# A change to a kernel

A Trainium2 kernel in raw Bass. Each change is traced through the code before it is run; then its result is given, and at the end why.

## The reference

~~~python
import math
import jax, jax.numpy as jnp
from jax import lax
import numpy as np
D_MODEL = 2048
BATCH = 1
SEQ = 256
DEPTH = 1
N_META = 16
MIX_WIDTH = D_MODEL
POOL_WIDTH = MIX_WIDTH // 2
CONV_WIDTH = MIX_WIDTH - POOL_WIDTH
POOL_WINDOWS = (2, 4, 8, 16)
N_POOL_GROUPS = len(POOL_WINDOWS)
POOL_GROUP_DIM = POOL_WIDTH // N_POOL_GROUPS
CONV_HEADS = 8
CONV_KSIZE = 31
IN_WIDTH = POOL_WIDTH + 2 * CONV_WIDTH
PEER_HEADS = 8
PEER_NKEYS = 128
PEER_EXPERTS = PEER_NKEYS * PEER_NKEYS
PEER_QDIM = 256
PEER_HALF = PEER_QDIM // 2
PEER_TOPK = 16
PEER_ROWS = 16
RMS_EPS = 1e-6
LN_EPS = 1e-5
kernel_name = "hymba_pool_conformer_peer_block"
def rms_norm(x, g):
    xf = x.astype(jnp.float32)
    y = xf * lax.rsqrt(jnp.mean(xf * xf, axis=-1, keepdims=True) + RMS_EPS)
    return (y * g.astype(jnp.float32)).astype(x.dtype)
def layer_norm(x, g, b):
    xf = x.astype(jnp.float32)
    mu = jnp.mean(xf, axis=-1, keepdims=True)
    xc = xf - mu
    var = jnp.mean(xc * xc, axis=-1, keepdims=True)
    y = xc * lax.rsqrt(var + LN_EPS) * g.astype(jnp.float32) + b.astype(jnp.float32)
    return y.astype(x.dtype)
def causal_multiscale_pool(xp):
    T = xp.shape[1]
    xf = xp.astype(jnp.float32)
    c0 = jnp.concatenate([jnp.zeros_like(xf[:, :1]), jnp.cumsum(xf, axis=1)], axis=1)
    t = jnp.arange(T, dtype=jnp.int32)
    win = jnp.array(POOL_WINDOWS, dtype=jnp.int32)
    lo = jnp.maximum(t[:, None] + 1 - win[None, :], 0)
    g_idx = jnp.arange(N_POOL_GROUPS, dtype=jnp.int32)[None, :]
    window_sum = c0[:, 1:] - c0[:, lo, g_idx]
    count = (t[:, None] + 1 - lo).astype(jnp.float32)
    mean = window_sum / count[None, :, :, None]
    return (mean - xf).astype(xp.dtype)
def causal_depthwise_conv(x, w, b):
    C = x.shape[-1]
    K = w.shape[0]
    y = lax.conv_general_dilated(
        x, w[:, None, :], window_strides=(1,), padding=[(K - 1, 0)],
        dimension_numbers=("NWC", "WIO", "NWC"), feature_group_count=C)
    return y + b
def peer_ffn(xn, wq, keys, down, up):
    B, T, D = xn.shape
    q = (xn @ wq).reshape(B, T, PEER_HEADS, 2, PEER_HALF)
    s = jnp.einsum("bthpd,hpnd->bthpn", q, keys).astype(jnp.float32)
    sv, si = lax.top_k(s, PEER_TOPK)
    cand_score = (sv[..., 0, :, None] + sv[..., 1, None, :]).reshape(B, T, PEER_HEADS, PEER_TOPK * PEER_TOPK)
    cand_idx = (si[..., 0, :, None] * PEER_NKEYS + si[..., 1, None, :]).reshape(B, T, PEER_HEADS, PEER_TOPK * PEER_TOPK)
    top_score, pos = lax.top_k(cand_score, PEER_TOPK)
    expert_idx = jnp.take_along_axis(cand_idx, pos, axis=-1)
    gate = jax.nn.softmax(top_score, axis=-1).astype(xn.dtype)
    R = B * T
    nb = R // PEER_ROWS
    def block(args):
        xb, ib, gb = args
        u = jnp.take(down, ib, axis=0)
        hidden = jnp.einsum("rd,rhkd->rhk", xb, u)
        act = gb * jax.nn.gelu(hidden, approximate=False)
        v = jnp.take(up, ib, axis=0)
        return jnp.einsum("rhk,rhkd->rd", act, v)
    out = lax.map(block, (xn.reshape(nb, PEER_ROWS, D),
                          expert_idx.reshape(nb, PEER_ROWS, PEER_HEADS, PEER_TOPK),
                          gate.reshape(nb, PEER_ROWS, PEER_HEADS, PEER_TOPK)))
    return out.reshape(B, T, D)
def setup_inputs(seed: int = 0) -> dict:
    key = jax.random.key(seed)
    ks = jax.random.split(key, 20)
    f32 = jnp.float32
    D, L = D_MODEL, DEPTH
    def nrm(k, shape, scale):
        return jax.random.normal(k, shape, f32) * scale
    return {
        "x": nrm(ks[0], (BATCH, SEQ, D), 1.0),
        "meta_tokens": nrm(ks[1], (N_META, D), 1.0),
        "mix_norm_g": 1.0 + nrm(ks[2], (L, D), 0.02),
        "w_in": nrm(ks[3], (L, D, IN_WIDTH), D ** -0.5),
        "pool_w": nrm(ks[4], (L, N_POOL_GROUPS, POOL_GROUP_DIM, POOL_GROUP_DIM), POOL_GROUP_DIM ** -0.5),
        "pool_scale": 1.0 + nrm(ks[5], (L, POOL_WIDTH), 0.02),
        "conv_dw_w": nrm(ks[6], (L, CONV_KSIZE, CONV_WIDTH), CONV_KSIZE ** -0.5),
        "conv_dw_b": nrm(ks[7], (L, CONV_WIDTH), 0.02),
        "conv_ln_g": 1.0 + nrm(ks[8], (L, CONV_WIDTH), 0.02),
        "conv_ln_b": nrm(ks[9], (L, CONV_WIDTH), 0.02),
        "conv_pw_w": nrm(ks[10], (L, CONV_WIDTH, CONV_WIDTH), CONV_WIDTH ** -0.5),
        "conv_pw_b": nrm(ks[11], (L, CONV_WIDTH), 0.02),
        "w_out": nrm(ks[12], (L, MIX_WIDTH, D), MIX_WIDTH ** -0.5),
        "ffn_norm_g": 1.0 + nrm(ks[13], (L, D), 0.02),
        "peer_wq": nrm(ks[14], (L, D, PEER_HEADS * PEER_QDIM), D ** -0.5),
        "peer_keys": nrm(ks[15], (L, PEER_HEADS, 2, PEER_NKEYS, PEER_HALF), PEER_HALF ** -0.5),
        "peer_down": nrm(ks[16], (L, PEER_EXPERTS, D), D ** -0.5),
        "peer_up": nrm(ks[17], (L, PEER_EXPERTS, D), 0.5),
        "final_norm_g": 1.0 + nrm(ks[18], (D,), 0.02),
    }
def reference(x, meta_tokens, mix_norm_g, w_in, pool_w, pool_scale, conv_dw_w, conv_dw_b,
              conv_ln_g, conv_ln_b, conv_pw_w, conv_pw_b, w_out, ffn_norm_g, peer_wq,
              peer_keys, peer_down, peer_up, final_norm_g):
    B = x.shape[0]
    meta = jnp.broadcast_to(meta_tokens[None].astype(x.dtype), (B, N_META, D_MODEL))
    h = jnp.concatenate([meta, x], axis=1)
    T = h.shape[1]
    for l in range(DEPTH):
        hn = rms_norm(h, mix_norm_g[l])
        proj = hn @ w_in[l]
        xp = proj[..., :POOL_WIDTH]
        xa = proj[..., POOL_WIDTH:POOL_WIDTH + CONV_WIDTH]
        xg = proj[..., POOL_WIDTH + CONV_WIDTH:]
        pooled = causal_multiscale_pool(xp.reshape(B, T, N_POOL_GROUPS, POOL_GROUP_DIM))
        ya = jnp.einsum("btgc,gcd->btgd", pooled, pool_w[l]).reshape(B, T, POOL_WIDTH) * pool_scale[l]
        glu = xa * jax.nn.sigmoid(xg)
        cv = causal_depthwise_conv(glu, conv_dw_w[l], conv_dw_b[l])
        cv = jax.nn.silu(layer_norm(cv, conv_ln_g[l], conv_ln_b[l]))
        yb = cv @ conv_pw_w[l] + conv_pw_b[l]
        h = h + jnp.concatenate([ya, yb], axis=-1) @ w_out[l]
        h = h + peer_ffn(rms_norm(h, ffn_norm_g[l]), peer_wq[l], peer_keys[l], peer_down[l], peer_up[l])
    h = rms_norm(h, final_norm_g)
    return h[:, N_META:]
_drawn_inputs = setup_inputs
def setup_inputs(seed=0):
    import zlib
    import numpy as np
    out = dict(_drawn_inputs(seed))
    spreads = {}
    factors = {}
    for name, (base, spread) in spreads.items():
        noise = np.random.default_rng([zlib.crc32(name.encode()), seed]).standard_normal(out[name].shape)
        drawn = base * np.exp(spread * noise) if base else spread * noise
        out[name] = __import__('jax').numpy.asarray(drawn.astype(out[name].dtype))
    for name, factor in factors.items():
        out[name] = (out[name] * factor).astype(out[name].dtype)
    return out
~~~

## The kernel

This version passes the check below. Parts that the changes do not touch are left out, as marked.

~~~python
from contextlib import ExitStack
import concourse.bass as bass
from concourse import mybir
P = 128
F32 = mybir.dt.float32
F32R = mybir.dt.float32r
BF16 = mybir.dt.bfloat16
U32 = mybir.dt.uint32
ALU = mybir.AluOpType
ACT = mybir.ActivationFunctionType
AX = mybir.AxisListType
D = 2048
KD = D // P
META, SEQ = 16, 256
T = META + SEQ
TT = SEQ // P
W = 1024
CT = W // P
TAPS = 31
PAD = TAPS - 1 - META
WINDOWS = (2, 4, 8, 16)
HEADS, TOPK, NKEYS = 8, 16, 128
SLOTS = HEADS * TOPK
RMS_EPS, LN_EPS = 1e-6, 1e-5
LOWEST = -3.4028235e38
CHUNK = 1024
# ... lines 27 to 30 left out
C_POOL = 2
C_OUT = 2 * KD
C_WQ = 2 * KD
FRONT = C_PROJ + C_PW + C_POOL + C_OUT + C_WQ
RAW = 4
PIECE = CHUNK // 2
SPLIT = 8
Q_PW = 2 * (C_PROJ - C_CONV)
Q_POOL = Q_PW + 2 * C_PW
Q_OUT = Q_POOL + 2 * C_POOL
Q_WQ = Q_OUT + 2 * C_OUT
Q_DOWN = Q_WQ + 2 * C_WQ
PIECES_WQ = 2 * C_WQ
UP0 = FRONT + 2 * NKEYS
HALF = NKEYS // 2
TOK = 4
# ... lines 47 to 49 left out
CONV_OPS = TAPS + 1
RANK_OPS = 32
# ... lines 52 to 57 stand in the diff
    spill_d = nc.dram_tensor("residual", (P, TT, D), F32, kind="Internal").ap()
    base = nc.sbuf_base + (-nc.sbuf_base) % 64
    top = [base]
    def at(name, shape, dt, offset):
        return nc.alloc_sbuf_tensor_at(name, shape, dt, offset=offset)
    def place(name, shape, dt):
        n = 2 if dt == BF16 else 4
        for s in shape[1:]:
            n *= s
        offset = top[0]
        top[0] += n + (-n) % 32
        return at(name, shape, dt, offset), offset
    gated, o_gated = place("gated", [P, NKEYS, SEQ], F32)
    raw, o_raw = place("raw", [P, RAW, CHUNK], F32)
    wh, _ = place("wh", [P, SPLIT, PIECE], F32R)
# ... lines 73 to 93 stand in the diff
    hn = early("hn", [P, KD, T], 0)
    glu = early("glu", [P, CT, PAD + T], 17408)
    cv = early("cv", [P, CT, SEQ], 26624)
# ... lines 97 to 102 stand in the diff
    pooled_l = early("pooled_l", [P, CT, SEQ], 65536, F32R)
    cv_sq = early("cv_sq", [P, CT, SEQ], 73728)
    act_cv = early("act_cv", [P, CT, SEQ], 90112)
    act_l = early("act_l", [P, CT, SEQ], 90112, F32R)
# ... lines 107 to 113 stand in the diff
    ones = early("ones", [P, P], 120320)
    junk = early("junk", [P, D], 120832)
    xn = early("xn", [P, TT, D], 0)
    keys = early("keys", [P, 2 * HEADS, NKEYS], 65536)
# ... lines 118 to 131 left out
    res2 = at("res2", [P, TT, D], F32, o_xl)
    fg = at("fg", [P, D], F32, o_xh)
    junk2 = at("junk2", [P, D], F32, o_xh + 8192)
    outb = at("outb", [P, TT, D], F32, o_raw)
    ctx = ExitStack()
    ps = ctx.enter_context(nc.psum_tensor("ps", [P, 8, 512], F32))
    def sem(name):
        return ctx.enter_context(nc.semaphore(name))
    s_hT = [sem(f"hT_loaded{g}") for g in range(4)]
    s_raw = [sem(f"raw_loaded{s}") for s in range(RAW)]
    s_vec, s_x, s_keys, s_fg, s_res2 = sem("vec_loaded"), sem("x_loaded"), sem("keys_loaded"), sem("fg_loaded"), sem("res2_loaded")
    s_spill, s_out = sem("residual_spilled"), sem("out_stored")
    ones_ready, iota_ready, pad_ready, ident_ready = sem("ones_ready"), sem("iota_ready"), sem("pad_ready"), sem("ident_ready")
    front_used, wh_ready, wl_ready, wq_low_ready, piece_used = (
        sem("front_used"), sem("wh_ready"), sem("wl_ready"), sem("wq_low_ready"), sem("piece_used"))
# ... lines 147 to 166 stand in the diff
    def loads(c):
        return 16 * (c // RAW + 1)
    def gated_tile(i):
        return gated[:, bass.ds(i, 1), :].rearrange("p a t -> p (a t)")
    def bcast(ap, count):
        return ap.rearrange("p (n o) -> p n o", o=1).broadcast_to((P, ap.shape[1], count))
    def raw_piece(q):
        c = C_CONV + q // 2
        return raw[:, c % RAW, q % 2 * PIECE:(q % 2 + 1) * PIECE]
    def low_piece(q):
# ... lines 177 to 188 stand in the diff
                sp.wait_ge(front_used, it * RAW + (u + 1 - RAW))
                sp.dma_start(raw[:, u, :], chunk(front_d, it * RAW + u)).then_inc(s_raw[u], 16)
        def after_split(c, it=0):
            q = 2 * (c - RAW - C_CONV) + 2
            sp.wait_ge(wl_ready, it * (2 * RAW) + (q if q <= Q_WQ else q - PIECES_WQ))
# ... lines 194 to 203 left out
        with sp.Fori(1, C_WQ // RAW) as it:
            for u in range(RAW):
                c = FRONT - C_WQ + u
                sp.wait_ge(wq_low_ready, it * (2 * RAW) + (2 * (u - RAW) + 2))
                sp.dma_start(raw[:, c % RAW, :], chunk(front_d, it * RAW + c)).then_inc(s_raw[c % RAW], 16)
        for u in range(RAW):
            sp.wait_ge(wq_low_ready, PIECES_WQ + 2 * (u - RAW) + 2)
            sp.dma_start(raw[:, (FRONT + u) % RAW, :], chunk(down_d, u)).then_inc(s_raw[(FRONT + u) % RAW], 16)
        for table, begin, skip in ((down_d, FRONT, 1), (up_d, UP0, 0)):
            with sp.Fori(skip, 2 * NKEYS // RAW) as it:
                for u in range(RAW):
                    after_split(begin + u + (RAW if skip else 0), it - 1 if skip else it)
# ... lines 216 to 224 stand in the diff
        nc.gpsimd.memset(glu[:, :, 0:PAD], 0.0).then_inc(pad_ready, 1)
        nc.gpsimd.iota(iota[:], [[1, P]], base=0, channel_multiplier=0,
# ... lines 227 to 232 stand in the diff
        step = 0
# ... lines 234 to 239 stand in the diff
                lo = 2 * span - 1
                nc.gpsimd.tensor_tensor(dst[:, tiles, lo:T], src[:, tiles, lo:T], src[:, tiles, lo - span:T - span],
                                        ALU.add).then_inc(pool_step, 1)
                step += 1
                pool.wait_ge(pool_step, step)
# ... lines 245 to 250 left out
            nc.gpsimd.tensor_tensor(pooled[:, tiles, :], dst[:, tiles, META:T], xp[:, tiles, META:T],
                                    ALU.subtract).then_inc(pooled_ready, 1)
        with pool.Fori(0, 2 * HEADS // 2) as it:
            for u in range(2):
                for part in range(4):
                    q = Q_WQ + 4 * u + part
                    pool.wait_ge(wh_ready, it * 8 + (q + 1))
# ... lines 258 to 277 stand in the diff
                if n % 2 == 0:
                    act.wait_ge(s_raw[c % RAW], it * 16 + loads(c))
                if n >= SPLIT:
                    act.wait_ge(piece_used, it * 8 + (n - SPLIT + 1))
                nc.scalar.activation(wh[:, n % SPLIT, :], raw_piece(n), ACT.Copy).then_inc(wh_ready, 1)
        for u in range(2):
# ... lines 284 to 293 stand in the diff
            act.wait_ge(piece_used, 4 * (n + 1))
            nc.scalar.activation(xp[:, n, :], ps[:, n % 4, 0:T], ACT.Copy).then_inc(xp_ready, 1)
# ... lines 296 to 299 left out
        nc.scalar.activation(cv_sq[:], cv[:], ACT.Square).then_inc(cvsq_ready, 1)
# ... lines 301 to 318 left out
        for m in range(CT):
# ... lines 320 to 323 left out
            if m % 2:
                g = m // 2
                act.wait_ge(pooled_ready, g + 1)
                nc.scalar.activation(pooled_h[:, 2 * g:2 * g + 2, :], pooled[:, 2 * g:2 * g + 2, :],
                                     ACT.Copy).then_inc(pooled_h_ready, 1)
        for m in range(CT):
            act.wait_ge(piece_used, Q_POOL + m // 2 + 1)
# ... lines 331 to 346 stand in the diff
            nc.scalar.activation(xh[:, k, :], ps[:, k % 8, 0:SEQ], ACT.Copy,
                                 scale=vec[:, V_FFN + k:V_FFN + k + 1]).then_inc(xh_ready, 1)
        def query(n, u):
            act.wait_ge(piece_used, n * 4 + (Q_WQ + 4))
            nc.scalar.activation(qT[:, u, :], ps[:, u, 0:SEQ], ACT.Copy).then_inc(q_ready, 1)
# ... lines 352 to 359 left out
        def gelu_into(out, i, u):
            act.wait_ge(piece_used, i * 4 + (Q_DOWN + 4))
            nc.scalar.activation(out, ps[:, u, 0:SEQ], ACT.Gelu).then_inc(gelu_ready, 1)
# ... lines 363 to 372 left out
        for r in range(2):
            nc.scalar.activation(slot_key[:, r, :], ps[:, 4 + r, 0:SEQ], ACT.Copy).then_inc(slot_ready, 1)
        nc.scalar.activation(slot_gate[:, 0, :], ps[:, 6, 0:SEQ], ACT.Copy).then_inc(slot_ready, 1)
        direct_tiles(ROUTE_TILE, HALF)
# ... lines 377 to 414 stand in the diff
                pe.wait_ge(s_raw[c % RAW], it * 32 + loads(c))
                for k in range(8):
                    kk = 8 * half + k
                    if first:
                        pe.wait_ge(hn_ready, kk + 1)
                    m = matmul(ps[:, u, 0:T], raw[:, c % RAW, k * P:(k + 1) * P], hn[:, kk, :],
                               start=(kk == 0), stop=(kk == KD - 1))
# ... lines 422 to 427 stand in the diff
                    pe.wait_ge(glu_ready, it * 2 + (u // 2 - 1))
                proj_tile(it, u)
        def split_products(out, weights, high_x, low_x, start, stop, swap=False):
            slot, cols = weights
            w_h, w_l = wh[:, slot, cols], wl[:, slot, cols]
            for a, b, begin, end in ((w_h, high_x, start, False), (w_h, low_x, False, False), (w_l, high_x, False, stop)):
                m = matmul(out, b, a, start=begin, stop=end) if swap else matmul(out, a, b, start=begin, stop=end)
            return m
        def piece_ready(q, it=0):
            if Q_WQ <= q < Q_DOWN:
                pe.wait_ge(wq_low_ready, it * 8 + (q - Q_WQ + 1))
            else:
                pe.wait_ge(wl_ready, it * 8 + (q + 1 - (PIECES_WQ if q >= Q_DOWN else 0)))
# ... lines 441 to 497 left out
        for half in range(2):
            for n in range(KD):
                k = (n + CT) % KD
                pe.wait_ge(yl_ready, n + 1 if half == 0 else KD)
                for w in range(2):
                    q = Q_OUT + 2 * (half * KD + n) + w
                    piece_ready(q)
                    for t in range(TT):
                        tok = slice(t * P, (t + 1) * P)
                        last = split_products(ps[:, 4 * (1 - half) + 2 * t + w, :], (q % SPLIT, slice(0, PIECE)),
                                              xh[:, k, tok], xl[:, k, tok], n == 0, n == KD - 1, swap=True)
                    last.then_inc(piece_used, 1)
        pe.wait_ge(ident_ready, 1)
        for k in range(KD):
# ... lines 512 to 518 stand in the diff
            if not (first and v < 2):
                pe.wait_ge(q_ready, it * 4 + (v - 1))
# ... lines 521 to 532 left out
        def scores(it, v, first=False):
            head, half = v // 2, v % 2
# ... lines 535 to 546 left out
        def queries(it, first=False):
# ... lines 548 to 556 left out
        def down_tile(it, u, first=False, steps=()):
# ... lines 558 to 593 left out
        with pe.Fori(PLAIN_TILES // 2 + 1, HALF // 2) as it:
            for u in range(2):
                down_tile(it, u, steps=[(it * 4 + (2 * u + v - 2 * PLAIN_TILES), v) for v in range(2)])
# ... lines 597 to 644 stand in the diff
                x = glu[:, bass.ds(c, 1), j:j + SEQ].rearrange("p a t -> p (a t)")
                w = vec[:, bass.ds(c * TAPS + (V_DW + j), 1)]
                if j in pieces:
                    low(pieces[j], 4)
                if j >= 2:
                    dve.wait_ge(tap_done, c * CONV_OPS + (j - 1))
# ... lines 651 to 668 left out
        mean = ps[:, 5:6, 0:SEQ].broadcast_to((P, CT, SEQ))
        v_.scalar_tensor_tensor(out=cv[:], in0=mean, scalar=-1.0 / W, in1=cv[:], op0=ALU.mult, op1=ALU.add).then_inc(xc_ready, 1)
# ... lines 671 to 684 left out
        for m in range(CT):
# ... lines 686 to 689 left out
            if m % 2:
                g = m // 2
                dve.wait_ge(pooled_h_ready, g + 1)
                v_.tensor_tensor(pooled_l[:, 2 * g:2 * g + 2, :], pooled[:, 2 * g:2 * g + 2, :],
                                 pooled_h[:, 2 * g:2 * g + 2, :].bitcast(F32), ALU.subtract).then_inc(pooled_l_ready, 1)
        for m in range(CT):
            dve.wait_ge(yh_ready, CT + m + 1)
            v_.scalar_tensor_tensor(out=xl[:, m, :], in0=ps[:, m % 4, 0:SEQ], scalar=vec[:, V_PS + m:V_PS + m + 1],
                                    in1=xh[:, m, :].bitcast(F32), op0=ALU.mult, op1=ALU.subtract).then_inc(yl_ready, 1)
        low(Q_OUT + 4, 4)
# ... lines 700 to 722 stand in the diff
                                    in1=xh[:, k, :].bitcast(F32), op0=ALU.mult, op1=ALU.subtract).then_inc(xl_ready, 1)
        done = [0]
# ... lines 725 to 729 left out
        def top16(values, indices, source, rest):
# ... lines 731 to 737 left out
                ranked(v_.max(values(t)[:, 8:16], rest(t)))
            for t in range(TT):
# ... lines 740 to 745 stand in the diff
            for t in range(TT):
                first = bcast(sv[:, t, h, 0, :], TOPK)
                second = sv[:, t, h, 1:2, :].broadcast_to((P, TOPK, TOPK))
# ... lines 749 to 751 left out
        dve.wait_ge(rank, RANK_OPS * HEADS)
        def down_low(it, u, parts=range(4)):
            for part in parts:
                low(Q_DOWN + 4 * u + part, 1, it)
# ... lines 756 to 759 left out
        flat = "p t h k -> p (t h k)"
# ... lines 761 to 771 stand in the diff
        tailed(v_.tensor_reduce(norm[:, 0, :], exp_, AX.X, ALU.add))
        down_low(1, 0)
# ... lines 774 to 801 left out
        def onehots(s, u, half, first=False):
            if not first:
                dve.wait_ge(g_done, s - 1)
            tok = bass.ds((s - (STEPS if half == 0 else 0)) * TOK, TOK)
            first_key, second_key = (slot_key[:, r:r + 1, tok] for r in range(2))
            v_.tensor_tensor(one_i[:, u], iota_tok[:, half * HALF:(half + 1) * HALF, :],
                             first_key.broadcast_to((P, HALF, TOK)), ALU.is_equal).then_inc(eq_ready, 1)
            v_.tensor_tensor(one_j[:, u], iota_tok[:], second_key.broadcast_to((P, P, TOK)), ALU.is_equal).then_inc(eq_ready, 1)
            dve.wait_ge(eq_ready, s * 2 + 2)
            v_.tensor_tensor(gate_i[:, u], one_i[:, u].rearrange("p (a i) t -> p a i t", a=1).broadcast_to((P, PARTS, HALF, TOK)),
                             slot_gate[:, :, tok].rearrange("p r (a t) -> p r a t", a=1).broadcast_to((P, PARTS, HALF, TOK)),
                             ALU.mult).then_inc(onehot_ready, 1)
        def take(s, u, half):
            dve.wait_ge(g_done, s + 1)
            dst = gated[:, half * HALF:(half + 1) * HALF, bass.ds((s - (STEPS if half == 0 else 0)) * TOK, TOK)]
            got = ps[:, 2 + u, 0:TOK * HALF].rearrange("p (t i) -> p i t", t=TOK)
            if half:
                v_.tensor_copy(dst, got).then_inc(g_read, 1)
            else:
                v_.tensor_tensor(dst, dst, got, ALU.mult).then_inc(g_read, 1)
        def meet(i, u):
            dve.wait_ge(gelu_ready, i + 1)
            v_.tensor_tensor(gated_tile(i), gated_tile(i), gelu[:, u, :], ALU.mult).then_inc(tile_ready, 1)
# ... lines 825 to 847 left out
        for u in range(2):
            down_low(HALF // 2, u)
            onehots(STEPS + u, u, 0)
            take(STEPS - 2 + u, u, 1)
# ... lines 852 to 892 stand in the diff
    import concourse.bacc as bacc
# ... lines 894 to 897 left out
    def stationary(w):
        rows, cols = w.shape
# ... lines 900 to 909 left out
    dw = a["conv_dw_w"][0].reshape(TAPS, CT, P).transpose(2, 1, 0).reshape(P, CT * TAPS)
    vec = np.concatenate([
        columns(a["mix_norm_g"][0], KD), columns(a["pool_scale"][0], CT), dw, columns(a["conv_dw_b"][0], CT),
        columns(a["conv_ln_g"][0], CT), columns(a["conv_ln_b"][0], CT), columns(a["conv_pw_b"][0], CT),
        columns(a["ffn_norm_g"][0], KD)], axis=1)
    arrays = {
        "hT": h.T.reshape(KD, P, T).transpose(1, 0, 2),
        "x": a["x"][0].reshape(TT, P, D).transpose(1, 0, 2),
        "front": front,
        "down": a["peer_down"][0].reshape(NKEYS, P, 2, 8, P).transpose(0, 2, 4, 3, 1).reshape(2 * NKEYS, P, CHUNK),
        "up": a["peer_up"][0].reshape(NKEYS, P, 2, CHUNK).transpose(0, 2, 1, 3).reshape(2 * NKEYS, P, CHUNK),
        "keys": a["peer_keys"][0].transpose(3, 0, 1, 2).reshape(P, 2 * HEADS, NKEYS),
        "vec": vec,
        "fg": np.broadcast_to(a["final_norm_g"], (P, D)),
    }
# ... lines 925 to 931 left out
~~~

## The check

Each version is built for the chip and then run in the instruction-level simulator with its race detector on. The run must end, and the outputs must be finite and agree with the reference within bounds. A version can fail by a data race, a semaphore race, a deadlock, NaN or inf, wrong values, a read of memory that it has not written, or a refusal by the build. The simulator fills memory that was never written with NaN and refuses most reads of bytes that still belong to an earlier tile.

## Change 1, to the kernel above

~~~diff
--- before.py
+++ after.py
@@ -52,6 +52,7 @@
 RANK_READ = (6, 16)
 TAIL_OPS = 19
 STEPS = SEQ // TOK
+WARM = 13
 V_MIX, V_PS, V_DW, V_DB, V_LG, V_LB, V_PB, V_FFN = 0, 16, 24, 272, 280, 288, 296, 304
 V_COLS = 320
 def bass_hymba_peer_block(nc, hT_d, x_d, front_d, down_d, up_d, keys_d, vec_d, fg_d, out_d):
@@ -73,21 +74,22 @@
     wl, _ = place("wl", [P, SPLIT, PIECE], F32R)
     xh, o_xh = place("xh", [P, KD, SEQ], F32R)
     xl, o_xl = place("xl", [P, KD, SEQ], F32R)
-    one_j, o_one = place("one_j", [P, 2, P, TOK], BF16)
-    one_i, _ = place("one_i", [P, 2, HALF, TOK], BF16)
+    one_j, _ = place("one_j", [P, 2, P, TOK], BF16)
+    one_i, o_one_i = place("one_i", [P, 2, HALF, TOK], BF16)
     gate_i, _ = place("gate_i", [P, 2, PARTS, HALF, TOK], BF16)
     gelu, o_gelu = place("gelu", [P, 2, SEQ], F32)
     slot_key, _ = place("slot_key", [P, 2, SEQ], BF16)
     slot_gate, _ = place("slot_gate", [P, PARTS, SEQ], BF16)
     small, _ = place("small", [P, 16], F32)
-    ident, _ = place("ident", [P, P], F32)
-    iota, _ = place("iota", [P, P], F32)
+    ah, o_ah = place("ah", [P, 2, SEQ], F32R)
+    al_0, _ = place("al_0", [P, SEQ], F32R)
     iota_tok, _ = place("iota_tok", [P, P, TOK], BF16)
     assert top[0] <= nc.sbuf_usable_end, (top[0], nc.sbuf_usable_end)
+    al = [al_0, at("al_1", [P, SEQ], F32R, o_one_i)]
+    ident = at("ident", [P, P], F32, o_ah)
+    iota = at("iota", [P, P], F32, o_ah + 4 * P)
     hnh = at("hnh", [P, KD, T], F32R, o_xh)
     hnl = at("hnl", [P, KD, T], F32R, o_xh + 4 * KD * T)
-    ah = at("ah", [P, 2, SEQ], F32R, o_one)
-    al = at("al", [P, 2, SEQ], F32R, o_one + 2048)
     gate_left = at("gate_left", [P, SEQ], F32, o_gelu)
     def early(name, shape, offset, dt=F32):
         return at(name, shape, dt, o_gated + offset)
@@ -97,6 +99,8 @@
     xp = early("xp", [P, CT, T], 34816)
     sum_a = early("sum_a", [P, CT, T], 43520)
     sum_b = early("sum_b", [P, CT, T], 52224)
+    squares = early("squares", [P, KD, T], 43520)
+    hT = early("hT", [P, KD, T], 65536)
     sig = early("sig", [P, 2, T], 60928)
     odd = early("odd", [P, SEQ], 63232)
     pooled = early("pooled", [P, CT, SEQ], 65536)
@@ -107,7 +111,6 @@
     act_h = early("act_h", [P, CT, SEQ], 0, F32R)
     pooled_h = early("pooled_h", [P, CT, SEQ], 8192, F32R)
     res = early("res", [P, TT, D], 98304)
-    sq = early("sq", [P, 2, T], 114688)
     rstd1 = early("rstd1", [P, T], 116864)
     rstd2 = early("rstd2", [P, SEQ], 118016)
     vec = early("vec", [P, V_COLS], 119040)
@@ -147,20 +150,24 @@
     hnh_ready, hnl_ready = sem("hnh_ready"), sem("hnl_ready")
     act_h_ready, act_l_ready, pooled_h_ready, pooled_l_ready = (
         sem("act_h_ready"), sem("act_l_ready"), sem("pooled_h_ready"), sem("pooled_l_ready"))
-    sq_ready, sq_used, var1, std1, rs1, hn_ready = sem("sq_ready"), sem("sq_used"), sem("var1"), sem("std1"), sem("rs1"), sem("hn_ready")
-    sig_ready, glu_ready, tap_done = sem("sig_ready"), sem("glu_ready"), sem("tap_done")
+    warm, half_ssq, table_ready = sem("warm"), sem("half_ssq"), sem("table_ready")
+    sq_ready, sq_added, ssq1, var1, std1, rs1, hn_ready = (
+        sem("sq_ready"), sem("sq_added"), sem("ssq1"), sem("var1"), sem("std1"), sem("rs1"), sem("hn_ready"))
+    gate_ready, value_ready, sig_ready, glu_ready, tap_done = (
+        sem("gate_ready"), sem("value_ready"), sem("sig_ready"), sem("glu_ready"), sem("tap_done"))
     mean_done, xc_ready, cvsq_ready, var_done = sem("mean_done"), sem("xc_ready"), sem("cvsq_ready"), sem("var_done")
     var2, std2, rs2, ln_ready, silu_ready = sem("var2"), sem("std2"), sem("rs2"), sem("ln_ready"), sem("silu_ready")
     xp_ready, pool_step, pooled_ready = sem("xp_ready"), sem("pool_step"), sem("pooled_ready")
     yh_ready, yl_ready, res_ready = sem("yh_ready"), sem("yl_ready"), sem("res_ready")
-    ssq3, var3, std3, rs3, xn_ready = sem("ssq3"), sem("var3"), sem("std3"), sem("rs3"), sem("xn_ready")
+    ssq3, sum3, var3, std3, rs3, xn_ready = sem("ssq3"), sem("sum3"), sem("var3"), sem("std3"), sem("rs3"), sem("xn_ready")
     xT_ps, xh_ready, xl_ready = sem("xT_ps"), sem("xh_ready"), sem("xl_ready")
     q_ready, score_done, rank = sem("q_ready"), sem("score_done"), sem("rank")
     z_ready, e_ready, tail, route_ps, slot_ready = sem("z_ready"), sem("e_ready"), sem("tail"), sem("route_ps"), sem("slot_ready")
     gelu_ready, tile_ready = sem("gelu_ready"), sem("tile_ready")
     eq_ready, onehot_ready, g_done, g_read = sem("eq_ready"), sem("onehot_ready"), sem("g_done"), sem("g_read")
     ah_ready, al_ready = sem("ah_ready"), sem("al_ready")
-    h3_ready, ssq4, var4, std4, rs4, fin = sem("h3_ready"), sem("ssq4"), sem("var4"), sem("std4"), sem("rs4"), sem("fin")
+    quarter_done, h3_ready, ssq4, sum4 = sem("quarter_done"), sem("h3_ready"), sem("ssq4"), sem("sum4")
+    var4, std4, rs4, fin = sem("var4"), sem("std4"), sem("rs4"), sem("fin")
     block = ctx.enter_context(nc.Block())
     def chunk(table, index):
         return table[bass.ds(index, 1)].rearrange("a p f -> (a p) f")
@@ -177,12 +184,14 @@
         return wl[:, q % SPLIT, :], raw_piece(q), wh[:, q % SPLIT, :].bitcast(F32)
     @block.sync
     def _(sp):
-        for g in range(4):
-            sp.dma_start(hn[:, 4 * g:4 * g + 4, :], hT_d[:, 4 * g:4 * g + 4, :]).then_inc(s_hT[g], 16)
-            if g == 0:
-                sp.dma_start(vec[:], vec_d).then_inc(s_vec, 16)
+        def load_tokens(g):
+            sp.dma_start(hT[:, 4 * g:4 * g + 4, :], hT_d[:, 4 * g:4 * g + 4, :]).then_inc(s_hT[g], 16)
+        load_tokens(0)
+        sp.dma_start(vec[:], vec_d).then_inc(s_vec, 16)
         for c in range(RAW):
             sp.dma_start(raw[:, c, :], chunk(front_d, c)).then_inc(s_raw[c], 16)
+            if c < 3:
+                load_tokens(c + 1)
         sp.dma_start(res[:], x_d).then_inc(s_x, 16)
         with sp.Fori(1, C_CONV // RAW + 1) as it:
             for u in range(RAW):
@@ -216,9 +225,11 @@
                     slot = (begin + u) % RAW
                     sp.dma_start(raw[:, slot, :], chunk(table, it * RAW + u)).then_inc(s_raw[slot], 16)
         for t in range(TT):
-            sp.wait_ge(fin, t + 1)
-            sp.dma_start(out_d[t], outb[:, t, :]).then_inc(s_out, 16)
-        sp.wait_ge(s_out, 16 * TT)
+            for half in range(2):
+                sp.wait_ge(fin, 4 * t + 2 * half + 2)
+                cols = slice(half * 1024, (half + 1) * 1024)
+                sp.dma_start(out_d[t][:, cols], outb[:, t, cols]).then_inc(s_out, 16)
+        sp.wait_ge(s_out, 16 * 2 * TT)
     @block.gpsimd
     def _(pool):
         nc.gpsimd.memset(ones[:], 1.0).then_inc(ones_ready, 1)
@@ -227,6 +238,10 @@
                        allow_small_or_imprecise_dtypes=True).then_inc(iota_ready, 1)
         nc.gpsimd.iota(small[:, 0:1], [[0, 1]], base=0, channel_multiplier=1,
                        allow_small_or_imprecise_dtypes=True).then_inc(iota_ready, 1)
+        for n, (a, b) in enumerate(((0, 4), (8, 12), (0, 8))):
+            pool.wait_ge(*((sq_ready, 2 * n + 2) if n < 2 else (sq_added, 2)))
+            nc.gpsimd.tensor_tensor(squares[:, a:a + 4, :], squares[:, a:a + 4, :], squares[:, b:b + 4, :],
+                                    ALU.add).then_inc(sq_added, 1)
         for k in range(KD):
             pool.wait_ge(hnh_ready, k + 1)
             nc.gpsimd.tensor_tensor(hnl[:, k, :], hn[:, k, :], hnh[:, k, :].bitcast(F32), ALU.subtract).then_inc(hnl_ready, 1)
@@ -234,6 +249,14 @@
         for g, window in enumerate(WINDOWS):
             tiles = slice(2 * g, 2 * g + 2)
             pool.wait_ge(xp_ready, 2 * g + 2)
+            if g == 0:
+                pool.wait_ge(rs1, 1)
+                pool.wait_ge(ssq1, 1)
+            nc.gpsimd.tensor_tensor(xp[:, tiles, :], xp[:, tiles, :],
+                                    rstd1[:].rearrange("p (a t) -> p a t", a=1).broadcast_to((P, 2, T)),
+                                    ALU.mult).then_inc(pool_step, 1)
+            step += 1
+            pool.wait_ge(pool_step, step)
             src, span = xp, 1
             while span < window:
                 dst = sum_b if src is sum_a else sum_a
@@ -258,20 +281,17 @@
                     nc.gpsimd.tensor_tensor(*low_piece(q), ALU.subtract).then_inc(wq_low_ready, 1)
     @block.scalar
     def _(act):
-        for k in range(KD):
-            if k % 4 == 0:
-                act.wait_ge(s_hT[k // 4], 16)
-            if k >= 2:
-                act.wait_ge(sq_used, k - 1)
-            nc.scalar.activation(sq[:, k % 2, :], hn[:, k, :], ACT.Square).then_inc(sq_ready, 1)
-        act.wait_ge(var1, 1)
-        nc.scalar.activation(rstd1[:], rstd1[:], ACT.Sqrt).then_inc(std1, 1)
+        for g in range(4):
+            act.wait_ge(s_hT[g], 16)
+            nc.scalar.activation(squares[:, 4 * g:4 * g + 4, :], hT[:, 4 * g:4 * g + 4, :], ACT.Square).then_inc(sq_ready, 1)
         for k in range(KD):
             act.wait_ge(hn_ready, k + 1)
             nc.scalar.activation(hnh[:, k, :], hn[:, k, :], ACT.Copy).then_inc(hnh_ready, 1)
+        act.wait_ge(var1, 1)
+        nc.scalar.activation(rstd1[:], rstd1[:], ACT.Sqrt).then_inc(std1, 1)
         def glu_gate(c, u):
-            act.wait_ge(front_used, c * 4 + 4)
-            nc.scalar.activation(sig[:, u, :], ps[:, 2 * u + 1, 0:T], ACT.Sigmoid).then_inc(sig_ready, 1)
+            act.wait_ge(gate_ready, c + 1)
+            nc.scalar.activation(sig[:, u, :], sig[:, u, :], ACT.Sigmoid).then_inc(sig_ready, 1)
         def high(q, count, it=0):
             for n in range(q, q + count):
                 c = C_CONV + n // 2
@@ -284,10 +304,8 @@
             glu_gate(u, u)
         with act.Fori(1, CT // 2 - 1) as it:
             for u in range(2):
-                act.wait_ge(glu_ready, it * 2 + (u - 1))
                 glu_gate(it * 2 + u, u)
         for u in range(2):
-            act.wait_ge(glu_ready, CT - 3 + u)
             glu_gate(CT - 2 + u, u)
             high(4 * u, 4)
         def keep_xp(n):
@@ -331,16 +349,26 @@
             nc.scalar.activation(xh[:, m, :], ps[:, m % 4, 0:SEQ], ACT.Copy,
                                  scale=vec[:, V_PS + m:V_PS + m + 1]).then_inc(yh_ready, 1)
         high(Q_OUT + 4, 4)
-        with act.Fori(1, 2 * C_OUT // 8) as it:
+        with act.Fori(1, 5) as it:
             high(Q_OUT, 8, it)
-        high(Q_WQ, 8)
         for t in range(TT):
-            act.wait_ge(res_ready, 4 + 2 * t + 2)
-            if t:
-                act.wait_ge(ssq3, t)
-            nc.scalar.activation(junk[:], res[:, t, :], ACT.Square, accum_out=small[:, 2 + t:3 + t]).then_inc(ssq3, 1)
+            act.wait_ge(res_ready, 2 * t + 2)
+            nc.scalar.activation(junk[:, t * 1024:(t + 1) * 1024], res[:, t, 0:1024], ACT.Square,
+                                 accum_out=small[:, 8 + 3 * t:9 + 3 * t]).then_inc(half_ssq, 1)
+        with act.Fori(5, 2 * C_OUT // 8) as it:
+            high(Q_OUT, 8, it)
+        high(Q_WQ, 6)
+        act.wait_ge(half_ssq, TT)
+        nc.scalar.activation(small[:, 1:2], small[:, 0:1], ACT.Sqrt).then_inc(table_ready, 1)
+        for w in range(2):
+            for t in range(TT):
+                n = 2 * w + t
+                act.wait_ge(res_ready, 4 + n + 1)
+                nc.scalar.activation(junk[:, n * 512:(n + 1) * 512], res[:, t, 1024 + w * 512:1536 + w * 512], ACT.Square,
+                                     accum_out=small[:, 9 + 3 * t + w:10 + 3 * t + w]).then_inc(ssq3, 1)
         act.wait_ge(var3, 1)
         nc.scalar.activation(small[:, 2:4], small[:, 2:4], ACT.Sqrt).then_inc(std3, 1)
+        high(Q_WQ + 6, 2)
         act.dma_start(spill_d, res[:]).then_inc(s_spill, 16)
         for k in range(KD):
             act.wait_ge(xT_ps, k + 1)
@@ -377,38 +405,49 @@
         for i in (HALF, HALF + 1):
             gelu_into(gelu[:, i % 2, :], i, i % 2)
             high(Q_DOWN + 8 + 4 * (i % 2), 4, HALF // 2)
-        with act.Fori(HALF // 2 + 1, NKEYS // 2) as it:
+        def high_gated(i, u):
+            nc.scalar.activation(ah[:, u, :], gated_tile(i), ACT.Copy).then_inc(ah_ready, 1)
+        with act.Fori(HALF // 2 + 1, NKEYS // 2 - 1) as it:
             for u in range(2):
                 act.wait_ge(tile_ready, it * 2 + (u - HALF - 1))
                 gelu_into(gelu[:, u, :], it * 2 + u, u)
                 high(Q_DOWN + 8 + 4 * u, 4, it)
-        def high_gated(i, u):
-            nc.scalar.activation(ah[:, u, :], gated_tile(i), ACT.Copy).then_inc(ah_ready, 1)
+        for u in range(2):
+            i = NKEYS - 2 + u
+            act.wait_ge(tile_ready, i - HALF - 1)
+            gelu_into(gelu[:, u, :], i, u)
+            high(Q_DOWN + 4 * i + 8, 4)
+            if u == 0:
+                for n in range(2):
+                    high_gated(HALF + n, n)
         act.dma_start(res2[:], spill_d).then_inc(s_res2, 16)
         act.dma_start(fg[:], fg_d).then_inc(s_fg, 16)
+        act.wait_ge(tile_ready, NKEYS - HALF)
         act.wait_ge(g_read, 2 * STEPS)
-        for i in range(2):
-            high_gated(i, i)
-        act.wait_ge(tile_ready, NKEYS - HALF)
         q_up = Q_DOWN + 4 * NKEYS
-        with act.Fori(0, NKEYS // 2 - 1) as it:
-            for u in range(2):
-                high(q_up + 8 + 4 * u, 4, it)
-                high_gated(it * 2 + (u + 2), u)
+        for lo, hi, shift in ((0, HALF // 2 - 1, HALF), (HALF // 2 - 1, NKEYS // 2 - 1, -HALF)):
+            with act.Fori(lo, hi) as it:
+                for u in range(2):
+                    high(q_up + 8 + 4 * u, 4, it)
+                    high_gated(it * 2 + (u + 2 + shift), u)
+        nc.scalar.activation(small[:, 1:2], small[:, 0:1], ACT.Sqrt).then_inc(table_ready, 1)
         for t in range(TT):
-            act.wait_ge(h3_ready, 4 * t + 4)
-            if t:
-                act.wait_ge(ssq4, t)
-            nc.scalar.activation(junk2[:], res2[:, t, :], ACT.Square, accum_out=small[:, 6 + t:7 + t]).then_inc(ssq4, 1)
+            for w in range(4):
+                act.wait_ge(h3_ready, 4 * t + w + 1)
+                if t:
+                    act.wait_ge(ssq4, w + 1)
+                nc.scalar.activation(junk2[:, w * 512:(w + 1) * 512],
+                                     res2[:, t, w * 512:(w + 1) * 512], ACT.Square,
+                                     accum_out=small[:, 8 + 4 * t + w:9 + 4 * t + w]).then_inc(ssq4, 1)
             act.wait_ge(var4, t + 1)
             nc.scalar.activation(small[:, 6 + t:7 + t], small[:, 6 + t:7 + t], ACT.Sqrt).then_inc(std4, 1)
     @block.tensor
     def _(pe):
         matmul = nc.tensor.matmul
         pe.wait_ge(ones_ready, 1)
-        for k in range(KD):
-            pe.wait_ge(sq_ready, k + 1)
-            matmul(ps[:, 4, 0:T], ones[:], sq[:, k % 2, :], start=(k == 0), stop=(k == KD - 1)).then_inc(sq_used, 1)
+        for _ in range(WARM):
+            m = matmul(ps[:, 7, 0:P], ones[:], ones[:], start=True, stop=True)
+        m.then_inc(warm, 1)
         def proj_tile(it, u, first=False):
             for half in range(2):
                 c = 2 * u + half
@@ -422,6 +461,11 @@
                 m.then_inc(front_used, 1)
         for u in range(4):
             proj_tile(0, u, first=(u == 0))
+            if u == 0:
+                pe.wait_ge(sq_added, 3)
+                for k in range(4):
+                    m = matmul(ps[:, 4, 0:T], ones[:], squares[:, k, :], start=(k == 0), stop=(k == 3))
+                m.then_inc(ssq1, 1)
         with pe.Fori(1, 2 * CT // 4) as it:
             for u in range(4):
                 if u % 2 == 0:
@@ -512,7 +556,7 @@
             if k >= 8:
                 pe.wait_ge(xl_ready, k - 7)
             for t in range(TT):
-                pe.wait_ge(xn_ready, TT if k else t + 1)
+                pe.wait_ge(xn_ready, k // 4 * TT + t + 1)
                 last = nc.tensor.transpose(ps[:, k % 8, t * P:(t + 1) * P], xn[:, t, k * P:(k + 1) * P], ident[:])
             last.then_inc(xT_ps, 1)
         def query(it, v, first=False):
@@ -597,48 +641,61 @@
         with pe.Fori(HALF // 2, NKEYS // 2) as it:
             for u in range(2):
                 down_tile(it, u, steps=[(it * 2 + u, u)])
-        def up_tile(it, u, start=False, stop=False):
+        q_up = Q_DOWN + 4 * NKEYS
+        def up_part(t, u, part, start=False, stop=False):
+            tok = slice(t * P, (t + 1) * P)
+            return split_products(ps[:, 4 * t + part, :], ((q_up + 4 * u + part) % SPLIT, slice(0, PIECE)), ah[:, u, tok],
+                                  al[u][:, tok], start, stop, swap=True)
+        def up_tile(it, u, start=False):
             pe.wait_ge(al_ready, it * 2 + (u + 1))
             for part in range(4):
-                q = Q_DOWN + 4 * NKEYS + 4 * u + part
-                piece_ready(q, it)
+                piece_ready(q_up + 4 * u + part, it)
+                if start:
+                    pe.wait_ge(*((gelu_ready, NKEYS - 1 + part) if part < 2 else (g_read, 2 * STEPS)))
                 for t in range(TT):
-                    tok = slice(t * P, (t + 1) * P)
-                    m = split_products(ps[:, 4 * t + part, :], (q % SPLIT, slice(0, PIECE)), ah[:, u, tok], al[:, u, tok],
-                                       start, stop, swap=True)
+                    m = up_part(t, u, part, start)
                 m.then_inc(piece_used, 1)
-        pe.wait_ge(gelu_ready, NKEYS)
-        pe.wait_ge(g_read, 2 * STEPS)
         up_tile(0, 0, start=True)
         up_tile(0, 1)
         with pe.Fori(1, NKEYS // 2 - 1) as it:
             for u in range(2):
                 up_tile(it, u)
-        up_tile(NKEYS // 2 - 1, 0)
-        up_tile(NKEYS // 2 - 1, 1, stop=True)
+        pe.wait_ge(al_ready, NKEYS)
+        piece_ready(Q_DOWN + 8 * NKEYS - 1)
+        for t in range(TT):
+            for u in range(2):
+                for part in range(4):
+                    m = up_part(t, u, part, stop=(u == 1))
+                    if u == 1:
+                        m.then_inc(quarter_done, 1)
     @block.vector
     def _(dve):
         v_ = nc.vector
         dve.wait_ge(iota_ready, 2)
         v_.tensor_scalar(ident[:], iota[:], small[:, 0:1], None, ALU.is_equal).then_inc(ident_ready, 1)
         v_.tensor_copy(iota_tok[:], bcast(iota[:], TOK)).then_inc(ident_ready, 1)
-        dve.wait_ge(sq_used, KD)
+        dve.wait_ge(s_vec, 16)
+        for k in range(KD):
+            if k % 4 == 0:
+                dve.wait_ge(s_hT[k // 4], 16)
+            v_.tensor_scalar(hn[:, k, :], hT[:, k, :], vec[:, V_MIX + k:V_MIX + k + 1], None, ALU.mult).then_inc(hn_ready, 1)
+        dve.wait_ge(ssq1, 1)
         v_.tensor_scalar(rstd1[:], ps[:, 4, 0:T], 1.0 / D, RMS_EPS, ALU.mult, ALU.add).then_inc(var1, 1)
         dve.wait_ge(std1, 1)
         v_.reciprocal(rstd1[:], rstd1[:]).then_inc(rs1, 1)
-        dve.wait_ge(s_vec, 16)
         dve.wait_ge(rs1, 1)
-        for k in range(KD):
-            v_.scalar_tensor_tensor(out=hn[:, k, :], in0=hn[:, k, :], scalar=vec[:, V_MIX + k:V_MIX + k + 1], in1=rstd1[:],
-                                    op0=ALU.mult, op1=ALU.mult).then_inc(hn_ready, 1)
         def low(q, count=4, it=0):
             for n in range(q, q + count):
                 dve.wait_ge(wh_ready, it * 8 + (n + 1))
                 v_.tensor_tensor(*low_piece(n), ALU.subtract).then_inc(wl_ready, 1)
         def conv_tile(c, u, pieces=()):
+            dve.wait_ge(front_used, c * 4 + 4)
+            v_.tensor_tensor(sig[:, u, :], ps[:, 2 * u + 1, 0:T], rstd1[:], ALU.mult).then_inc(gate_ready, 1)
+            value = glu[:, bass.ds(c, 1), PAD:PAD + T].rearrange("p a t -> p (a t)")
+            v_.tensor_tensor(value, ps[:, 2 * u, 0:T], rstd1[:], ALU.mult).then_inc(value_ready, 1)
+            dve.wait_ge(value_ready, c + 1)
             dve.wait_ge(sig_ready, c + 1)
-            v_.tensor_tensor(glu[:, bass.ds(c, 1), PAD:PAD + T].rearrange("p a t -> p (a t)"), ps[:, 2 * u, 0:T],
-                             sig[:, u, :], ALU.mult).then_inc(glu_ready, 1)
+            v_.tensor_tensor(value, value, sig[:, u, :], ALU.mult).then_inc(glu_ready, 1)
             dve.wait_ge(glu_ready, c + 1)
             acc = cv[:, bass.ds(c, 1), :].rearrange("p a t -> p (a t)")
             for j in range(TAPS):
@@ -700,23 +757,31 @@
         with dve.Fori(1, 5) as it:
             low(Q_OUT, 8, it)
         dve.wait_ge(s_x, 16)
-        def join(half):
-            dve.wait_ge(piece_used, Q_OUT + (half + 1) * 2 * KD)
-            for t in range(TT):
-                for w in range(2):
-                    part = res[:, t, half * 1024 + w * 512:half * 1024 + w * 512 + 512]
-                    v_.tensor_tensor(part, part, ps[:, 4 * (1 - half) + 2 * t + w, :], ALU.add).then_inc(res_ready, 1)
-        join(0)
+        def join(half, w, t):
+            part = res[:, t, half * 1024 + w * 512:half * 1024 + w * 512 + 512]
+            v_.tensor_tensor(part, part, ps[:, 4 * (1 - half) + 2 * t + w, :], ALU.add).then_inc(res_ready, 1)
+        dve.wait_ge(piece_used, Q_OUT + 2 * KD)
+        for t in range(TT):
+            for w in range(2):
+                join(0, w, t)
         with dve.Fori(5, 2 * C_OUT // 8) as it:
             low(Q_OUT, 8, it)
-        join(1)
-        dve.wait_ge(ssq3, TT)
+        for w in range(2):
+            dve.wait_ge(piece_used, Q_WQ - 1 + w)
+            for t in range(TT):
+                join(1, w, t)
+        dve.wait_ge(ssq3, 2 * TT)
+        dve.wait_ge(half_ssq, TT)
+        v_.tensor_reduce(small[:, 2:4], small[:, 8:14].rearrange("p (t n) -> p t n", t=TT), AX.X, ALU.add).then_inc(sum3, 1)
+        dve.wait_ge(sum3, 1)
         v_.tensor_scalar(small[:, 2:4], small[:, 2:4], 1.0 / D, RMS_EPS, ALU.mult, ALU.add).then_inc(var3, 1)
         dve.wait_ge(std3, 1)
         v_.reciprocal(small[:, 2:4], small[:, 2:4]).then_inc(rs3, 1)
         dve.wait_ge(rs3, 1)
-        for t in range(TT):
-            v_.tensor_scalar(xn[:, t, :], res[:, t, :], small[:, 2 + t:3 + t], None, ALU.mult).then_inc(xn_ready, 1)
+        for w in range(4):
+            for t in range(TT):
+                v_.tensor_scalar(xn[:, t, w * 512:(w + 1) * 512], res[:, t, w * 512:(w + 1) * 512], small[:, 2 + t:3 + t], None,
+                                 ALU.mult).then_inc(xn_ready, 1)
         for k in range(KD):
             dve.wait_ge(xh_ready, k + 1)
             v_.scalar_tensor_tensor(out=xl[:, k, :], in0=ps[:, k % 8, 0:SEQ], scalar=vec[:, V_FFN + k:V_FFN + k + 1],
@@ -740,6 +805,8 @@
                 ranked(v_.max_index(indices(t)[:, 8:16], values(t)[:, 8:16], rest(t)))
         for h in range(HEADS):
             for half in range(2):
+                if h == HEADS - 1:
+                    low(Q_DOWN + 4 * half, 4)
                 dve.wait_ge(score_done, 2 * h + half + 1)
                 top16(lambda t: sv[:, t, h, half, :], lambda t: si_u[:, t, h, half, :],
                       lambda t: ps[:, 2 + h % 2 * 2 + half, t * P:(t + 1) * P], lambda t: left[:, t, :])
@@ -761,11 +828,9 @@
         top = topv[:].rearrange("p t h k -> p (t h) k")
         exp_ = route[:, 2].rearrange("p t (h k) -> p (t h) k", h=HEADS)
         v_.tensor_tensor(exp_, top, top[:, :, 0:1].broadcast_to((P, TT * HEADS, TOPK)), ALU.subtract).then_inc(z_ready, 1)
-        down_low(0, 0)
         tailed(v_.tensor_copy(si[:].rearrange("p t h c k -> p (t h c k)"), si_u[:].rearrange("p t h c k -> p (t h c k)")))
         tailed(v_.tensor_scalar(pos_u[:, 0, :], pos[:].rearrange(flat), 4, None, ALU.logical_shift_right))
         tailed(v_.tensor_scalar(pos_u[:, 1, :], pos[:].rearrange(flat), TOPK - 1, None, ALU.bitwise_and))
-        down_low(0, 1)
         dve.wait_ge(tail, 3)
         tailed(v_.tensor_copy(pos_f[:], pos_u[:]))
         dve.wait_ge(e_ready, 1)
@@ -852,41 +917,52 @@
         dve.wait_ge(gelu_ready, HALF)
         dve.wait_ge(g_read, STEPS)
         meet(HALF, 0)
-        with dve.Fori(HALF // 2 + 1, NKEYS // 2) as it:
-            for u in range(2):
-                down_low(it, u)
-                onehots(it * 2 + u, u, 0)
-                take(it * 2 + (u - 2), u, 0)
-                meet(it * 2 + (u - 1), 1 - u)
-        def low_gated(i, u):
-            dve.wait_ge(ah_ready, i + 1)
-            v_.tensor_tensor(al[:, u, :], gated_tile(i), ah[:, u, :].bitcast(F32), ALU.subtract).then_inc(al_ready, 1)
+        def low_gated(i, n, u):
+            dve.wait_ge(ah_ready, n + 1)
+            v_.tensor_tensor(al[u][:], gated_tile(i), ah[:, u, :].bitcast(F32), ALU.subtract).then_inc(al_ready, 1)
+        def one_step_tile(it, u):
+            down_low(it, u)
+            onehots(it * 2 + u, u, 0)
+            take(it * 2 + (u - 2), u, 0)
+            meet(it * 2 + (u - 1), 1 - u)
+        with dve.Fori(HALF // 2 + 1, NKEYS // 2 - 1) as it:
+            for u in range(2):
+                one_step_tile(it, u)
+        one_step_tile(NKEYS // 2 - 1, 0)
+        low_gated(HALF, 0, 0)
+        one_step_tile(NKEYS // 2 - 1, 1)
+        dve.wait_ge(onehot_ready, 2 * STEPS)
+        low_gated(HALF + 1, 1, 1)
         q_up = Q_DOWN + 4 * NKEYS
-        low(q_up, 8)
+        low(q_up, 4)
         for u in range(2):
             take(2 * STEPS - 2 + u, u, 0)
+        low(q_up + 4, 4)
         meet(NKEYS - 1, 1)
-        for u in range(2):
-            low_gated(u, u)
-        with dve.Fori(0, NKEYS // 2 - 1) as it:
-            for u in range(2):
-                low(q_up + 8 + 4 * u, 4, it)
-                low_gated(it * 2 + (u + 2), u)
+        for lo, hi, shift in ((0, HALF // 2 - 1, HALF), (HALF // 2 - 1, NKEYS // 2 - 1, -HALF)):
+            with dve.Fori(lo, hi) as it:
+                for u in range(2):
+                    low(q_up + 8 + 4 * u, 4, it)
+                    low_gated(it * 2 + (u + 2 + shift), it * 2 + (u + 2), u)
         dve.wait_ge(s_res2, 16)
         dve.wait_ge(s_fg, 16)
-        dve.wait_ge(piece_used, Q_DOWN + 8 * NKEYS)
         for t in range(TT):
             for w in range(4):
+                dve.wait_ge(quarter_done, 4 * t + w + 1)
                 part = res2[:, t, w * 512:(w + 1) * 512]
                 v_.tensor_tensor(part, part, ps[:, 4 * t + w, :], ALU.add).then_inc(h3_ready, 1)
-        for t in range(TT):
-            dve.wait_ge(ssq4, t + 1)
-            v_.tensor_scalar(small[:, 6 + t:7 + t], small[:, 6 + t:7 + t], 1.0 / D, RMS_EPS, ALU.mult, ALU.add).then_inc(var4, 1)
+            dve.wait_ge(ssq4, 4 * t + 4)
+            mean = small[:, 6 + t:7 + t]
+            v_.tensor_reduce(mean, small[:, 8 + 4 * t:12 + 4 * t], AX.X, ALU.add).then_inc(sum4, 1)
+            dve.wait_ge(sum4, t + 1)
+            v_.tensor_scalar(mean, mean, 1.0 / D, RMS_EPS, ALU.mult, ALU.add).then_inc(var4, 1)
             dve.wait_ge(std4, t + 1)
-            v_.reciprocal(small[:, 6 + t:7 + t], small[:, 6 + t:7 + t]).then_inc(rs4, 1)
+            v_.reciprocal(mean, mean).then_inc(rs4, 1)
             dve.wait_ge(rs4, t + 1)
-            v_.scalar_tensor_tensor(out=outb[:, t, :], in0=res2[:, t, :], scalar=small[:, 6 + t:7 + t], in1=fg[:],
-                                    op0=ALU.mult, op1=ALU.mult).then_inc(fin, 1)
+            for w in range(4):
+                cols = slice(w * 512, (w + 1) * 512)
+                v_.scalar_tensor_tensor(out=outb[:, t, cols], in0=res2[:, t, cols], scalar=mean, in1=fg[:, cols],
+                                        op0=ALU.mult, op1=ALU.mult).then_inc(fin, 1)
     ctx.close()
 def kernel(**inputs):
     import numpy as np
~~~

### Trace

1. Hunks, in order.
 - Constant `WARM`.
 - SBUF: `ah`, `al_0` get their own places; `al_1` aliases `one_i`; `ident`, `iota` alias `ah`.
 - Early region: `squares` at 43520, `hT` at 65536, `sq` gone.
 - New semaphores.
 - SP: `hT` goes to its own buffer, output is stored in halves.
 - Pool: adds over `squares`, and `xp` scaled by `rstd1`.
 - ACT front: grouped squares, sigmoid in place on `sig`.
 - ACT middle: partial `ssq3` sums in `small`, `high` calls reordered.
 - ACT end: `high_gated` gets a `shift`.
 - PE: warm matmuls in bank 7, ssq in bank 4 after the first tile, finer `xn_ready`, new `up_tile` waits, final two tiles reordered by token.
 - DVE: `hn` without rstd, scaling in `conv_tile`, `join` split, `low(Q_DOWN...)` moved into head 7, `low_gated` with shift, finer tail.

2. Space. `ah` 2048 + `al_0` 1024 are added and `ident` + `iota` 1024 go, so growth is 2048 bytes. `PARTS`, the base and the usable end are not printed, so the total cannot be formed. `hnl` ends at o_xh + 34816, which is 2048 past `xl`. That is exactly `one_j`, so it reaches neither `one_i` nor `ident`.

3. Early aliases. `squares` is 43520..60928, and `sig` starts at 60928. Does Pool's `sum_a` overwrite `squares` while PE reads it? `pool.wait_ge(ssq1, 1)` precedes the first sum. `hT` is 65536..82944 under `pooled` and `cv_sq`; ACT finishes 16 `hnh` copies behind `hn_ready` before any `xp_ready`, so both readers of `hT` are done. Closed.

4. Sum of squares. Pool op 1 adds 4:8 to 0:4 after `sq_ready` 2. Op 2 adds 12:16 to 8:12 after 4. Op 3 waits `sq_added` 2. PE waits 3 and sums four tiles, which covers all 16. Is there a cycle? PE's first tile needs `hn_ready` 16, and DVE makes that without rstd. Then come `ssq1`, `var1`, `std1`, `rs1`. ACT reaches `var1` after the `hnh` copies, which need only `hn_ready`. No cycle.

5. Deferred scale. Value and gate are both multiplied by `rstd1` in `conv_tile`, and `xp` by Pool before pooling, so the algebra holds. For c=0, `front_used` 4 gives banks 0 and 1. ACT waits `gate_ready` c+1 and DVE waits `value_ready` and `sig_ready`. For c=2, `sig[0]` is rewritten by DVE after its own read at c=0, and ACT's write at c=0 was met by `sig_ready`. PE reuses bank 0 or 1 only at `glu_ready` it*2-1, after both PSUM reads. Bank 4 is read by DVE while PE writes banks 0..3. Closed.

6. Residual join. Half 1, w=0 finishes with piece Q_WQ-2, so count Q_WQ-1 fits `Q_WQ - 1 + w`. DVE reads banks 0 and 2 while PE finishes w=1 in banks 1 and 3. ACT's `4 + n + 1` with n=2w+t matches join order. The accumulators are columns 8, 9, 10 and 11, 12, 13, and the reduce reads 8:14. ACT's `small[:, 0:1]` was written by Pool; DVE waited `iota_ready` before anything that leads to `res_ready`, so it is ordered. The `xn` pieces are issued w outer, t inner, and PE waits `k // 4 * TT + t + 1`: k=0 gives 1, 2; k=15 gives 7, 8. Good.

7. Moved `low(Q_DOWN + 4 * half, 4)`. Could DVE wait for `wh` pieces that ACT only makes after `z_ready`? ACT's query lines are left out. The visible rolling pattern, `high` eight pieces ahead of its tile, puts these in the last two queries. Their scores need banks already released by head 5. No cycle shows in the printed lines.

8. End aliases. ACT writes `ah[:, 0]` over `ident` and `iota` only in the last gelu pair, well after the transposes and `iota_tok`. `al_1` covers `one_i`, whose printed reader is DVE's `gate_i` product; `dve.wait_ge(onehot_ready, 2 * STEPS)` closes it. The first up tile writes banks 0, 4 after `gelu_ready` 127, banks 1, 5 after 128, and the rest after `g_read` 128. Bank 0 was read by gelu 126 and bank 1 by gelu 127. Closed. The cycle check: `low_gated(HALF, 0, 0)` needs `ah_ready` 1, which needs gelu 126 and PE's tile 126, whose weights come from the preceding `one_step_tile(NKEYS // 2 - 1, 0)`. No cycle.

9. Is the order of gated tiles the order of the up weights? Count up tiles by n. n=0,1 take `high_gated(HALF + n, n)`, gated tiles 64, 65. In the first loop it=0 gives n=2,3, tiles 66, 67; it=30 gives n=62,63, tiles 126, 127. In the second, it=31 gives n=64,65, tiles 0, 1; it=62 gives n=126,127, tiles 62, 63. DVE's `low_gated` uses the same tiles, so high and low agree. All 128 tiles occur once, rotated by 64.

10. Weights for n: the SP loop over `(up_d, UP0, 0)` issues `chunk(table, it * RAW + u)` as context in the diff, unchanged. Up tile n uses pieces q_up+4n..+3, chunks 2n and 2n+1 of `up_d`. The host array is `a["peer_up"][0].reshape(NKEYS, P, 2, CHUNK).transpose(0, 2, 1, 3)`, outside every hunk, so chunks 2n, 2n+1 hold the rows of first key n. Before the change n met gated tile n, which matches this layout. Now n=0 multiplies gated tile 64 by up rows of key 0.

11. Could something else rotate one side? `down` is in order 0..127 and still feeds gelu tile i into `gated_tile(i)`; `take` with half=1 still fills gated 64..127 with first keys 64..127. `q_up` and the slot indices only select piece positions, and the final two tiles use the same positions. No printed line rotates `up`, and the left-out lines are unchanged by the diff.

12. Effect. Every expert activation multiplies the up row of an expert 64 first-keys away. `peer_up` is random with scale 0.5, so the whole PEER term is replaced by an unrelated finite one of equal size, added to the residual before the final norm. That is not rounding.

13. Tail. `quarter_done` goes 1..4 for t=0 and 5..8 for t=1, matching `4 * t + w + 1`. `fin` 2, 4, 6, 8 match the half stores, and `s_out` reaches 64. The final accumulators are columns 8..15, inside `small`'s 16. Closed.

14. Weighing. The synchronisation closes wherever it is printed, and the space total stays open. The certain fault on any schedule is the half rotation of gated tiles against unrotated up chunks. The forecast is a run that ends with finite but wrong values.

Verdict before the run: it gives wrong values (chance of passing: 5 in 100).

### Result

The version gave wrong values.

~~~text
output 0 (1, 256, 2048): relative error 2.655e-01 (under 2e-2 is asked for); farthest at (0, 73, 134): 0.4960448741912842 for 1.9675747156143188
~~~

## Trying a fix

Steps 9 and 10 found this: up tile n meets gated tile (n + 64) mod 128. The relative error 2.655e-01, against 2e-2, is the finite PEER error step 12 expects. Rotating `up` on the host restores the pairing and keeps the change's early `high_gated(HALF + n, n)`.

~~~diff
--- before.py
+++ after.py
@@ -994,5 +994,5 @@
         "front": front,
         "down": a["peer_down"][0].reshape(NKEYS, P, 2, 8, P).transpose(0, 2, 4, 3, 1).reshape(2 * NKEYS, P, CHUNK),
-        "up": a["peer_up"][0].reshape(NKEYS, P, 2, CHUNK).transpose(0, 2, 1, 3).reshape(2 * NKEYS, P, CHUNK),
+        "up": np.roll(a["peer_up"][0].reshape(NKEYS, P, 2, CHUNK), -HALF, axis=0).transpose(0, 2, 1, 3).reshape(2 * NKEYS, P, CHUNK),
         "keys": a["peer_keys"][0].transpose(3, 0, 1, 2).reshape(P, 2 * HEADS, NKEYS),
         "vec": vec,
~~~

The roll by `-HALF` puts first key n + 64, modulo 128, at chunks 2n and 2n + 1, so n = 0 meets key 64 and n = 64 meets key 0. Shape, DMA order, waits and SBUF total stay as they were. The remaining risk is a second numeric fault hidden under this error, or a left-out host line that already relies on the unrotated array. Both look unlikely. Chance of passing: 94 in 100.

The patched version passed the check.

The run confirms that rotating the host's `up` by `-HALF` cures the fault for this check; the patched version was not run on a chip. It keeps the change's new tile order. The forecast's two risks, a hidden numeric fault and a left-out host line, did not show. The passing run does not show that the hunks are each sound, as no run tested them alone.

## Why change 1 failed

The rule is that both factors of a product must carry the same expert index; it comes from the code. Before the change, `high_gated` and `low_gated` counted the tiles from 0 upward, as the `up` chunks do, so the pairing held without being stated in the printed lines. A chip would be harmed too, because the pairing is fixed arithmetic and not timing; not run.

The trace in hindsight. The forecast before the first run was right. Steps 9 and 10 decided it, by counting the tile order trip by trip against the host packing.

Step 3 is wrong in one detail. It puts `hT`, "65536..82944", "under `pooled` and `cv_sq`", but `cv_sq` ends at 73728 + 8192 = 81920. The last 1024 bytes lie beyond both, and whatever early buffer may stand there is in left-out lines.

Step 7 rested on left-out ACT and PE lines and on a "visible rolling pattern". Step 2 left the space total open. The patched version passed and differs only in host packing, so the result settles both for this check.

To carry over. When a change reorders the tiles of a sum of products, count which index each operand carries at the first, middle and last trip, and follow the streamed operand back to the host code that packs it.
